# A change to a kernel

A Trainium2 kernel in raw Bass. Each change is traced through the code before it is run; then its result is given, and at the end why.

## The inputs

From the reference program:

~~~python
D_MODEL = 1024
BATCH = 1
SEQ = 512
DEPTH = 1
CHUNK = 64
N_MEM = 256
A_HEADS = 8
A_HEAD_DIM = 64
A_WIDTH = A_HEADS * A_HEAD_DIM
DECAY_LORA = 64
AAA_LORA = 64
GATE_LORA = 128
LNX_EPS = 64e-5
B_BLOCKS = 8
B_WIDTH = 512
B_BLOCK_DIM = B_WIDTH // B_BLOCKS
B_CONV = 4
LRU_C = 8.0
X_HEADS = 4
X_HEAD_DIM = D_MODEL // X_HEADS
D_FF = 2816
FFN_CONV = 3
NORM_EPS = 1e-6
RWKV_COLS = 3 * A_WIDTH + DECAY_LORA + AAA_LORA + GATE_LORA
P_IN = RWKV_COLS + 2 * B_WIDTH + 2 * D_MODEL
DEPTH_2 = 2
DEEPNORM_ALPHA = (2 * DEPTH_2) ** 0.25
DEEPNORM_BETA = (8 * DEPTH_2) ** -0.25
LN_EPS = 1e-5
RMS_EPS = 1e-6
NUM_BUCKETS = 32
REL_MAX_DIST = 2048
REL_HEADS = 4
GDN_HEADS = 6
GDN_DK = 128
GDN_DV = 128
GDN_CONV = 4
GDN_CHUNK = 64
GDN_QK = GDN_HEADS * GDN_DK
GDN_V = GDN_HEADS * GDN_DV
SWA_CONFIGS = ((128, 1), (512, 4), (2048, 16))
SWA_GROUPS = len(SWA_CONFIGS)
SWA_HEADS = 4
SWA_HEAD_DIM = 64
SWA_BLOCK = 128
SWA_QKV = SWA_GROUPS * SWA_HEADS * SWA_HEAD_DIM
DIFF_HEADS = 4
def setup_inputs(seed=0):
    out = dict(first_inputs(seed))
    for name, value in second_inputs(seed + 1).items():
        if name != "x":
            out[name + "_2"] = value
    return out
def setup_inputs(seed=0):
    import zlib
    import numpy as np
    out = dict(_drawn_inputs(seed))
    spreads = {}
    factors = {'k_k': 8.0,
     'k_a': 2.711,
     'lnx_g': 3.281,
     'lnx_b': 8.0,
     'conv_b_b': 3.028,
     'b_rg_a': 8.0,
     'b_rg_x': 8.0,
     'norm_x_g': 8.0,
     'norm_mem_g': 6.599,
     'ffn_conv_b': 4.787,
     'rel_bias_2': 4.539,
     'gdn_norm_w_2': 5.49,
     'diff_lambda_2': 8.0,
     'diff_norm_w_2': 6.988,
     'gla_w_gate_2': 3.25,
     'gla_b_gate_2': 8.0,
     'gla_norm_w_2': 7.445,
     'ffn_conv_b_2': 6.484}
    for name, (base, spread) in spreads.items():
        noise = np.random.default_rng([zlib.crc32(name.encode()), seed]).standard_normal(out[name].shape)
        drawn = base * np.exp(spread * noise) if base else spread * noise
        out[name] = jnp.asarray(drawn.astype(out[name].dtype))
    for name, factor in factors.items():
        out[name] = (out[name] * factor).astype(out[name].dtype)
    return out
~~~

## The kernel

This version passes the check below. Parts that the changes do not touch are left out, as marked.

~~~python
from contextlib import ExitStack, contextmanager
import math
import numpy as np
import concourse.bass as bass
from concourse import mybir
F32 = mybir.dt.float32
F32R = mybir.dt.float32r
ALU = mybir.AluOpType
ACT = mybir.ActivationFunctionType
AX_X = mybir.AxisListType.X
P = 128
S, D = 512, 1024
NT, ND = S // P, D // P
# ... lines 14 to 23 left out
GDN_HEADS, GDN_CONV = 6, 4
SWA_GROUPS, SWA_HEADS, SWA_DIM = 3, 4, 64
SWA_DIL = 4
# ... lines 27 to 32 left out
RAW, SPLIT, CHUNK = 3, 4, 8 * P
BANKS = 6
G0_W, G1_W, TZ_W = 516, 256, 896
# ... lines 36 to 51 left out
    at = np.cumsum([0] + [len(x) for x in parts])
# ... lines 53 to 56 left out
class Steps:
    def __init__(self, eng, sem):
        self.eng, self.sem, self.n = eng, sem, 0
    def __call__(self, ins):
        ins.then_inc(self.sem, 1)
        self.n += 1
    def wait(self):
        self.eng.wait_ge(self.sem, self.n)
    def one(self, ins):
        self(ins)
        self.wait()
STAGES = [0]
@contextmanager
def stage(nc, *names):
    STAGES[0] += 1
    sems = [nc.alloc_semaphore(f"{name}_{STAGES[0]}") for name in names]
    with nc.Block(no_gpsimd_drain=True) as block:
        yield (block, *sems)
    nc.clear_and_free_semaphores(sems)
    nc.all_engine_barrier(sem_only=True)
@contextmanager
def Memory(nc):
    with ExitStack() as stack:
        def tensor(name, *shape, dtype=F32):
            STAGES[0] += 1
            return stack.enter_context(nc.sbuf_tensor(f"{name}_{STAGES[0]}", list(shape), dtype))
        yield tensor
# ... lines 84 to 87 left out
    def at(self, name, kb, *shape, dtype=F32):
        STAGES[0] += 1
        return self.nc.alloc_sbuf_tensor_at(f"{name}_{STAGES[0]}", list(shape), dtype,
                                            offset=self.base + int(kb * 1024))
    @contextmanager
    def above(self, kb):
        STAGES[0] += 1
        with self.nc.sbuf_tensor(f"below_{STAGES[0]}", [P, self.base - self.nc.sbuf_base + int(kb * 1024)],
                                 mybir.dt.uint8):
            yield
# ... lines 98 to 100 left out
        self.raw = [mem(f"w_raw{i}", P, CHUNK) for i in range(RAW)]
        self.high = [mem(f"w_high{i}", P, CHUNK, dtype=F32R) for i in range(SPLIT)]
        self.low = [mem(f"w_low{i}", P, CHUNK, dtype=F32R) for i in range(SPLIT)]
        self.landed = [nc.alloc_semaphore(f"w_landed{i}") for i in range(RAW)]
        self.used, self.high_done, self.low_done = (nc.alloc_semaphore(f"w_{n}") for n in ("used", "high", "low"))
        self.free = [nc.alloc_semaphore(f"bank_free{i}") for i in range(BANKS)]
        self.source, self.order, self.after, self.unit, self.groups = [], {}, {}, {}, {}
# ... lines 108 to 134 left out
        self.after[name, n] = len(self.source)
# ... lines 136 to 143 left out
        self.after[name, g] = len(self.source)
# ... lines 145 to 184 left out
    def end(self, name):
        return self.finish[name]
    def ahead(self, name, n):
        return self.after[name, n] + SPLIT
    def wait(self, eng, name, n):
        eng.wait_ge(self.used, self.after[name, n])
    def bank(self, PS, *key):
        return PS[self.unit[key] % BANKS]
    def freed(self, ins, *key):
        return ins.then_inc(self.free[self.unit[key] % BANKS], 1)
    def evacuated(self, eng, *key):
        u = self.unit[key]
        eng.wait_ge(self.free[u % BANKS], u // BANKS + 1)
    def emptied(self, eng, name, blocks):
        for n in range(max(0, blocks - BANKS), blocks):
            self.evacuated(eng, name, n)
# ... lines 201 to 204 left out
    def sums(self, pe, PS, name, group, high, low, ready=None):
# ... lines 206 to 211 left out
        first = 8 * group[0][1]
# ... lines 213 to 229 left out
        first, blocks, tiles = self.groups[name][g]
# ... lines 231 to 248 left out
        self.nc, self.x, self.gain, self.high, self.low = nc, x, gain, high, low
        self.S = {n: R[prefix + n] for n in FOLD}
        self.sq, self.acc, self.rstd, self.var = sq, acc, rstd, var
# ... lines 252 to 276 left out
    def act_rstd(self, act, C):
        act.wait_ge(self.S["var_ok"], 1)
        self.nc.scalar.activation(self.rstd[:], self.var, ACT.Ln, bias=C["rms_eps"][:, 0:1]).then_inc(
            self.S["rstd_ok"], 1)
        act.wait_ge(self.S["rstd_ok"], 1)
        self.nc.scalar.activation(self.rstd[:], self.rstd[:], ACT.Exp, scale=-0.5).then_inc(self.S["rstd_ok"], 1)
# ... lines 283 to 285 left out
        self.nc, self.x, self.ready, self.gain, self.bias, self.high, self.low = nc, x, ready, gain, bias, high, low
        self.S = {n: R[prefix + n] for n in LN}
        self.minus_gain = minus_gain
        a = arena
        self.sq = [a.at("ln_sq", 8, P, 512), a.at("ln_sq", 10, P, 512)]
        self.sum, self.squares = a.at("ln_sum", 12, P, 512), a.at("ln_squares", 14, P, 512)
        self.rstd, self.mean = a.at("ln_rstd", 0, P, 512), a.at("ln_mean", 2, P, 512)
# ... lines 293 to 386 left out
def region(nc, *names):
    STAGES[0] += 1
    sems = [nc.alloc_semaphore(f"{name}_{STAGES[0]}") for name in names]
    with nc.Block(no_gpsimd_drain=True) as block:
        yield block, dict(zip(names, sems, strict=True))
    nc.clear_and_free_semaphores(sems)
    nc.all_engine_barrier(sem_only=True)
def split_high(nc, act, src, high, k, done):
    nc.scalar.activation(high[:, k, :], src[:, k, :], ACT.Copy).then_inc(done, 1)
def split_low(nc, dve, src, high, low, k, high_done, done):
    dve.wait_ge(high_done, k + 1)
    nc.vector.tensor_tensor(low[:, k, :], src[:, k, :], high[:, k, :].bitcast(F32), ALU.subtract).then_inc(done, 1)
def trios(blocks):
    return [[(n, 0) for n in blocks[0:3]]] + [[(n, 0)] for n in blocks[3:]]
# ... lines 401 to 403 left out
def normalise(nc, C, PS, src, dst, gain, width=S, bias=None, eps=NORM_EPS, scratch=None, final=None):
    centred = dst if bias is not None else src
    final = dst if final is None else final
# ... lines 407 to 409 left out
        rstd = mem("rstd", P, width)
# ... lines 411 to 450 left out
    groups = [(a, min(a + 4, heads)) for a in range(0, heads, 4)]
# ... lines 452 to 594 left out
                            ins = nc.vector.tensor_scalar(dst, src, it["scale"], None, ALU.mult)
                        else:
                            ins = nc.vector.scalar_tensor_tensor(dst, src, it["scale"], bias, ALU.mult, ALU.add)
# ... lines 598 to 643 left out
    last = taps.shape[1] - 1
# ... lines 645 to 652 left out
def project(nc, W, PS, name, src, evac):
    who, emit = evac
    blocks, width = len(W.groups[name]), src.shape[2]
    with stage(nc, "high_ok", "low_ok", "own") as (block, high_ok, low_ok, own), Memory(nc) as mem:
        high, low = [mem(n, P, src.shape[1], width, dtype=F32R) for n in ("act_high", "act_low")]
        @block.sync
        def _(sp):
            W.load(sp, W.end(name) + SPLIT + RAW)
        @block.tensor
        def _(pe):
            for group in W.groups[name]:
                W.sums(pe, PS, name, group, high, low, low_ok if group == W.groups[name][0] else None)
# ... lines 665 to 693 left out
        high, low = [mem(n, P, ND, src.shape[2], dtype=F32R) for n in ("act_high", "act_low")]
        @block.sync
        def _(sp):
            W.load(sp, W.end(name) + SPLIT + RAW)
        @block.tensor
        def _(pe):
            pe.wait_ge(low_ok, ND)
            for g in range(len(W.groups[name])):
                W.sums_rows(pe, PS, name, g, lambda t, k, j: t[:, k, chunk(j)], high, low)
# ... lines 703 to 717 left out
        def _(dve):
            W.split_low(dve, W.first(name) + SPLIT)
            for k in range(ND):
                split_low(nc, dve, src, high, low, k, high_ok, low_ok)
            for g in range(len(W.groups[name])):
                W.split_low(dve, W.ahead(name, g))
def mixer_projection(nc, C, W, PS, h, M, PXY):
    with stage(nc, "mixed", "high_ok", "low_ok", "own") as (block, mixed, high_ok, low_ok, own), Memory(nc) as mem:
        high, low = (mem(n, P, ND, S, dtype=F32R) for n in ("act_high", "act_low"))
        raw = [mem(f"raw{i}", P, S) for i in range(2)]
        diff = mem("diff", P, S)
        blocks = len(W.groups["mix_in"])
        @block.sync
        def _(sp):
            W.load(sp, W.end("mix_in") + SPLIT + RAW)
        @block.tensor
        def _(pe):
            for n, group in enumerate(W.groups["mix_in"]):
                W.sums(pe, PS, "mix_in", group, high, low, low_ok if n == 0 else None)
        @block.scalar
        def _(act):
# ... lines 739 to 741 left out
            for n in range(blocks):
# ... lines 743 to 746 left out
                dst = raw[n % 2][:] if n < RWKV_BLOCKS else PXY[:, n - RWKV_BLOCKS, :]
# ... lines 748 to 778 left out
        def _(pe):
            for k in range(NB):
                pe.wait_ge(conv, k + 1)
                nc.tensor.matmul(PS[2 * k][:], C["w_rg_a"][:, k, :], xb[:, k, :], start=True, stop=True)
                nc.tensor.matmul(PS[2 * k + 1][:], C["w_rg_x"][:, k, :], xb[:, k, :], start=True,
                                 stop=True).then_inc(gates, 1)
# ... lines 785 to 833 left out
def rwkv_prepare(nc, C, PS, M, LD, CU, KN, BV):
    r, k, v = (M[:, 4 * i:4 * i + 4, :] for i in range(3))
    with stage(nc, "squashed", "lora", "act_done", "dve_done", "head_sums", "own_v") as (
# ... lines 837 to 839 left out
        scaled = mem("scaled", P, S)
# ... lines 841 to 874 left out
                steps(nc.vector.tensor_tensor_scan(CU[:, n, :], C["restart"][:], LD[:, n, :], 0.0, ALU.mult, ALU.add))
# ... lines 876 to 884 left out
def rwkv_chunk(nc, C, PS, M, LD, CU, KN, BV, ST, Y, n):
# ... lines 886 to 888 left out
    with Memory(nc) as mem:
# ... lines 890 to 894 left out
        with stage(nc, "exponent", "expd", "own_v", "own_a") as (block, exponent, expd, own_v, own_a), \
# ... lines 896 to 898 left out
            end = CU[:, :, n * P + P - 1:n * P + P].broadcast_to([P, NA, P])
# ... lines 900 to 949 left out
            def _(act):
                for i, dst in enumerate((VT, KET, BET)):
                    act.wait_ge(turned, i + 1)
                    nc.scalar.activation(dst[:], PS[5 + i][:], ACT.Copy).then_inc(rows_ready, 1)
                act.wait_ge(rows_ready, 3)
# ... lines 955 to 1018 left out
def rwkv_finish(nc, C, PS, M, Y):
    r, k, v = (M[:, 4 * i:4 * i + 4, :] for i in range(3))
    with stage(nc, "gated", "mean", "var", "bonus", "dve_done", "act_done", "own_v") as (
            block, gated, mean, var, bonus, dve_done, act_done, own_v), Memory(nc) as mem:
        rk, sq, rstd = mem("rk", P, NA, S), mem("sq", P, NA, S), mem("rstd", P, NA, S)
# ... lines 1024 to 1056 left out
        def _(dve):
# ... lines 1058 to 1065 left out
            for j in range(NA):
                ins = nc.vector.tensor_tensor(Y[:, j, :], Y[:, j, :], PS[j][:], ALU.subtract)
# ... lines 1068 to 1078 left out
            ins.then_inc(dve_done, 1)
# ... lines 1080 to 1085 left out
            for j in range(NA):
                steps(nc.vector.scalar_tensor_tensor(Y[:, j, :], Y[:, j, :], C["lnx_b"][:, j:j + 1], v[:, j, :],
                                                     ALU.add, ALU.add))
            steps.wait()
# ... lines 1090 to 1174 stand in the diff
    q, k, v = (QKV[:, H * i:H * i + H, t] for i in range(3))
    groups = [(0, 4), (4, H)]
    with Memory(nc) as mem:
# ... lines 1178 to 1184 left out
            def _(pe):
                for h in range(H):
                    nc.tensor.matmul(bank(PS, 0, h), C["pick"][:, h, :], GAM[:, t], start=True, stop=True)
                    nc.tensor.matmul(bank(PS, 2, h), C["pick"][:, h, :], BETA[:, t], start=True, stop=True)
                nc.tensor.matmul(PS[4][:, 0:H], GAM[:, t], C["ident"][0:H, 0:H], start=True, stop=True)
                nc.tensor.matmul(PS[4][:, H:2 * H], BETA[:, t], C["ident"][0:H, 0:H], start=True,
                                 stop=True).then_inc(spread, 1)
# ... lines 1192 to 1250 left out
                steps.one(nc.vector.tensor_tensor(MT[:], MT[:], C["before"][:, None, :].broadcast_to([P, H, P]), ALU.mult))
# ... lines 1252 to 1303 left out
        def _(pe):
            for n in range(2):
                last = nc.tensor.matmul(PS[n][:], C["gla_gate"][:, chunk(n)], GD[:], start=True, stop=True)
            last.then_inc(projected, 1)
# ... lines 1308 to 1328 left out
                steps(nc.vector.tensor_tensor_scan(CU[:, n, :], C["restart"][:], z[:, n, :], 0.0, ALU.mult, ALU.add))
            steps.wait()
def gla_chunk(nc, C, PS, Q, K, V, CU, ST, O, n):
# ... lines 1332 to 1334 left out
    with Memory(nc) as mem:
# ... lines 1336 to 1375 left out
        with stage(nc, "sums", "read", "kept", "state") as (block, sums, read, kept, state):
# ... lines 1377 to 1401 left out
            def _(act):
                act.wait_ge(sums, 2)
                nc.scalar.activation(KER[:], PS[1][:, 0:2 * P], ACT.Copy).then_inc(read, 1)
# ... lines 1405 to 1411 left out
            def _(dve):
                dve.wait_ge(sums, 1)
                for g in range(2):
                    ins = nc.vector.tensor_tensor(AT[:, g::2, :], PS[4 * g][:, 0:2 * P].rearrange(
                        "p (h t) -> p h t", t=P), C["until"][:, None, :].broadcast_to([P, 2, P]), ALU.mult)
                ins.then_inc(kept, 1)
                dve.wait_ge(sums, 4)
                for j in range(2):
# ... lines 1420 to 1426 stand in the diff
        rs = mem("rs", P, heads, S)
# ... lines 1428 to 1434 stand in the diff
                    act.wait_ge(summed, b - 1)
                nc.scalar.activation(sq[b % 2][:], O[:, b, :], ACT.Square).then_inc(squared, 1)
                if b:
                    act.wait_ge(summed, b)
                    steps(nc.scalar.activation(rs[:, b - 1, :], PS[(b - 1) % 4][:], ACT.Ln, bias=C["rms_eps"][:, 0:1]))
            act.wait_ge(summed, heads)
# ... lines 1441 to 1443 left out
            for b in range(heads):
                nc.scalar.activation(rs[:, b, :], rs[:, b, :], ACT.Exp, scale=-0.5).then_inc(rstd_ok, 1)
        @block.tensor
        def _(pe):
            for b in range(heads):
                pe.wait_ge(squared, b + 1)
                if b >= 4:
                    pe.wait_ge(own_a, b - 3)
                nc.tensor.matmul(PS[b % 4][:], C["mean_head"][:], sq[b % 2][:], start=True, stop=True).then_inc(summed, 1)
# ... lines 1453 to 1462 left out
def load(nc, items):
    with stage(nc, "landed") as (block, landed):
        @block.sync
        def _(sp):
            for dst, src in items[0::2]:
                sp.dma_start(dst, src).then_inc(landed, 16)
            sp.wait_ge(landed, 16 * len(items))
        @block.scalar
        def _(act):
            for dst, src in items[1::2]:
                act.dma_start(dst, src).then_inc(landed, 16)
def score_biases(nc, C, PS, A, scratch):
    _, at = one_hot_positions()
    L = scratch.shape[2]
    with Memory(nc) as mem:
        table, rep, hot = mem("table", 33, SWA_HEADS), mem("rep", 33, SWA_HEADS, P), mem("hot", 33, L)
        rows = mem("rows", P, SWA_HEADS, L)
# ... lines 1480 to 1490 left out
            def _(dve):
                nc.vector.memset(table[32:33, :], MASKED).then_inc(filled, 1)
                dve.wait_ge(landed, 32)
                dve.wait_ge(filled, 1)
                nc.vector.tensor_copy(rep[:], table[:, :, None].broadcast_to([33, SWA_HEADS, P])).then_inc(filled, 1)
# ... lines 1496 to 1513 left out
def bias_cuts(scratch, G0, G12, TZ):
    _, at = one_hot_positions()
    long = scratch.shape[2]
    near, far = [], []
# ... lines 1518 to 1524 left out
def diff_lambda(nc, C, PS, lp):
    with stage(nc, "products", "sums", "expd") as (block, products, sums, expd), Memory(nc) as mem:
# ... lines 1527 to 1537 left out
        def _(pe):
            pe.wait_ge(products, 1)
            nc.tensor.matmul(PS[0][:, 0:2], C["ones"][0:64, :], prod[:], start=True, stop=True).then_inc(sums, 1)
        @block.scalar
        def _(act):
            act.wait_ge(sums, 1)
            nc.scalar.activation(e[:], PS[0][:, 0:2], ACT.Exp).then_inc(expd, 1)
# ... lines 1545 to 1547 left out
        def _(dve):
            for t in tensors:
                nc.vector.memset(t, 0.0).then_inc(cleared, 1)
            dve.wait_ge(cleared, len(tensors))
def residual_region(nc, C, W, PS, A, x, o, keep):
    high_o, low_o = (A.at(n, kb, P, ND, S, dtype=F32R) for n, kb in (("o_high", 72), ("o_low", 88)))
    high, low = (A.at(n, kb, P, ND, S, dtype=F32R) for n, kb in (("x_high", 104), ("x_low", 120)))
    FH, FL = (A.at(n, kb, P, NF, S, dtype=F32R) for n, kb in (("f_high", 16), ("f_low", 60)))
    g = [A.at("gate", kb, P, S) for kb in (0, 2)]
# ... lines 1557 to 1572 stand in the diff
                W.sums(pe, PS, "co", group, high_o, low_o, R["o_low"])
            W.sums(pe, PS, "ffn_in", W.groups["ffn_in"][0], high, low, R["low_ok"])
            ffn_norm.pe(pe, C)
            for group in W.groups["ffn_in"][1:]:
# ... lines 1577 to 1601 stand in the diff
            for k in range(ND):
                split_high(nc, act, o, high_o, k, R["o_high"])
# ... lines 1604 to 1609 left out
            for i in range(NF):
                W.split_high(act, W.ahead("ffn_in", 2 * i))
                act.wait_ge(R["gate_ready"], i + 1)
                nc.scalar.activation(g[i % 2][:], g[i % 2][:], ACT.Gelu_apprx_tanh).then_inc(R["act_ready"], 1)
                W.split_high(act, W.ahead("ffn_in", 2 * i + 1))
                act.wait_ge(R["product"], i + 1)
                nc.scalar.activation(FH[:, i, :], g[i % 2][:], ACT.Copy).then_inc(R["f_high"], 1)
            for n in range(ND):
# ... lines 1618 to 1646 stand in the diff
            W.split_low(dve, W.first("co") + SPLIT)
            for k in range(ND):
# ... lines 1649 to 1653 left out
            def product_low(i):
                dve.wait_ge(R["f_high"], i + 1)
                nc.vector.tensor_tensor(FL[:, i, :], g[i % 2][:], FH[:, i, :].bitcast(F32),
                                        ALU.subtract).then_inc(R["f_low"], 1)
# ... lines 1658 to 1664 left out
            for i in range(NF):
# ... lines 1666 to 1670 left out
                if i >= 2:
                    dve.wait_ge(R["f_low"], i - 1)
                causal_conv(nc, steps, g[i % 2][:], raw[:], taps[:, i, :], bias[:, i:i + 1],
                            S).then_inc(R["gate_ready"], 1)
# ... lines 1675 to 1681 left out
                dve.wait_ge(R["act_ready"], i + 1)
                nc.vector.tensor_tensor(g[i % 2][:], g[i % 2][:], val[:], ALU.mult).then_inc(R["product"], 1)
            product_low(NF - 1)
            for n in range(ND):
                add_to_x("ffn_out", n)
# ... lines 1687 to 1711 stand in the diff
                ffn_norm.pool(pool, k)
            for k in range(ND - 1):
                last_norm.pool(pool, k)
def layer_region(nc, C, W, PS, A, x, O, layer, odd=None, out=None):
    mixed, ffn_in, ffn_out = ("even_out", "odd_out")[layer], f"ffn_in_{layer}", f"ffn_out_{layer}"
    high_o, low_o = (A.at(n, kb, P, 8, S, dtype=F32R) for n, kb in (("o_high", 72), ("o_low", 88)))
    high, low = (A.at(n, kb, P, ND, S, dtype=F32R) for n, kb in (("x_high", 104), ("x_low", 120)))
    FH, FL = (A.at(n, kb, P, NF, S, dtype=F32R) for n, kb in (("f_high", 16), ("f_low", 60)))
    g, val = [A.at("gate", kb, P, S) for kb in (0, 2)], A.at("val", 4, P, S)
    taps, bias = C["ffn_conv_w2"][:, layer, :, :], C["ffn_conv_b2"][:, layer, :]
    with region(nc, "o_high", "o_low", "act_ready", "product", "f_high", "f_low", "own", "biases", "gd",
# ... lines 1723 to 1728 left out
        def _(sp):
            W.load(sp, (W.end("gla_v") if odd else W.end(ffn_out)) + SPLIT + RAW)
            if out is not None:
                for k in range(ND):
                    sp.wait_ge(R["b_x_final"], k + 1)
                    sp.dma_start(out[:, k, :], x[:, k, :]).then_inc(R["stored"], 16)
                sp.wait_ge(R["stored"], 16 * ND)
# ... lines 1736 to 1765 left out
        def _(act):
# ... lines 1767 to 1796 left out
            def rows(name, dst):
# ... lines 1798 to 1803 left out
            for n in range(8):
                W.split_high(act, W.ahead("gla_qkr", n))
                W.wait(act, "gla_qkr", n)
                W.freed(nc.scalar.activation(odd["QKR"][:, n, :], W.bank(PS, "gla_qkr", n)[:], ACT.Copy,
                                             scale=64 ** -0.5 if n < 2 else 1.0), "gla_qkr", n)
# ... lines 1809 to 1859 left out
                nc.vector.tensor_tensor(g[i % 2][:], g[i % 2][:], val[:], ALU.mult).then_inc(R["product"], 1)
# ... lines 1861 to 1881 left out
ONE = lambda blocks: [[(n, 0)] for n in range(blocks)]
PROJECTIONS = [
# ... lines 1884 to 1890 stand in the diff
    ("odd_out", trios(range(8))), ("ffn_in_1", trios(range(2 * NF))), ("ffn_out_1", deep_blocks()),
]
CONSTANTS = [
# ... lines 1894 to 1896 left out
    ("w0", (P, NA)), ("a0", (P, NA)), ("k_k", (P, NA)), ("k_a", (P, NA)), ("r_k", (P, NA)), ("lnx_g", (P, NA)),
    ("lnx_b", (P, NA)), ("conv_b_w", (P, NB, B_CONV)), ("conv_b_b", (P, NB)),
# ... lines 1899 to 1905 stand in the diff
    ("ffn_conv_w2", (P, 2, 2 * NF, FFN_CONV)), ("ffn_conv_b2", (P, 2, 2 * NF)),
    ("ln_g", (P, 4, ND)), ("ln_b", (P, 4, ND)),
]
def derive(nc, A, C, mem):
# ... lines 1910 to 1934 stand in the diff
        W = Weights(nc, keep, PROJECTIONS, A)
        x = keep("x", P, ND, S)
        C, items = {}, [(x[:], A["x"])]
# ... lines 1938 to 1944 left out
        E = Arena(nc)
# ... lines 1946 to 1948 left out
        def add_to(t, factor=1.0):
# ... lines 1950 to 1954 left out
        with Memory(nc) as mem:
            h, YB, Y = mem("h", P, ND, S), mem("y_b", P, NB, S), mem("y_a", P, NA, S)
            normalise(nc, C, PS, x, h, C["norm_mix_g"])
            with Memory(nc) as rw:
                M = rw("mixed", P, RWKV_BLOCKS, S)
                with Memory(nc) as m2:
                    PXY = m2("pxy", P, 2 * NB, S)
# ... lines 1962 to 1966 left out
                LD, CU = x[:, 0:NA, :], x[:, NA:2 * NA, :]
# ... lines 1968 to 1996 left out
        with E.above(64), Memory(nc) as mem:
# ... lines 1998 to 2002 left out
            raw = o[:, :, 0:NMEM]
# ... lines 2004 to 2009 left out
            for hd in range(X_HEADS):
                for t in range(NT):
# ... lines 2012 to 2016 left out
                        "values": [lambda part, hd=hd, j=j: v[:, 2 * hd + part, j, :] for j in range(2)],
                        "parts": 2, "out": (0, P, o[:, 2 * hd:2 * hd + 2, chunk(t)]),
# ... lines 2019 to 2033 stand in the diff
            for hd in range(SWA_HEADS):
                b, o = hd // 2, slice(64 * (hd % 2), 64 * (hd % 2) + 64)
                for r in range(SWA_DIL):
                    items.append({
# ... lines 2038 to 2043 left out
                        "values": [lambda part, j=j, b=b, o=o: vs[:, b, j, o] for j in range(NT)] + [
                            lambda part, g=g, b=b, r=r, o=o: vs[:, 2 * g + b, r, o] for g in (1, 2)],
# ... lines 2046 to 2063 stand in the diff
        layer_region(nc, C, W, PS, E, x, OE, 0, odd={
            "qk": qk, "vd": vd, "QKR": QKR, "vg": vg, "GD": GD, "biases": far})
        with E.above(82), Memory(nc) as m2:
# ... lines 2067 to 2081 left out
        with E.above(82), Memory(nc) as m2:
            CU, ST = m2("cu", P, 2, S), m2("state", P, 2, P)
# ... lines 2084 to 2091 left out
        layer_region(nc, C, W, PS, E, x, OD, 1, out=out)
# ... lines 2093 to 2130 left out
def kernel(**inputs):
# ... lines 2132 to 2146 left out
        "swa_qk": tiled(even[:, 3072 + g:3072 + g + 1536]), "swa_v": tiled(even[:, 3072 + g + 1536:]),
        "gdn_in": tiled(even[:, 0:3072]), "w_ba": rows_of(even[:, 3072:3072 + g]),
# ... lines 2149 to 2155 left out
        "gdn_conv": taps(I["gdn_conv_w_2"][0]),
# ... lines 2157 to 2175 left out
    arrays, A = {}, {}
    for name, v in a.items():
        arrays[f"in_{name}_dram"] = np.ascontiguousarray(v)
        A[name] = nc.dram_tensor(f"in_{name}_dram", v.shape, F32, kind="ExternalInput").ap()
# ... lines 2180 to 2185 left out
~~~

## The check

Each version is built for the chip and then run in the instruction-level simulator with its race detector on. The run must end, and the outputs must be finite and agree with the reference within bounds. A version can fail by a data race, a semaphore race, a deadlock, NaN or inf, wrong values, a read of memory that it has not written, or a refusal by the build. The simulator fills memory that was never written with NaN and refuses most reads of bytes that still belong to an earlier tile.

## Change 1, to the kernel above

~~~diff
--- before.py
+++ after.py
@@ -1090,85 +1090,6 @@
             steps.one(nc.vector.tensor_tensor(Y[:], Y[:], G[:], ALU.mult))
 def bank(PS, base, h):
     return PS[base + h // 4][:, chunk(h % 4)]
-def conv_silu_normalise(nc, C, PS, QKV):
-    H = GDN_HEADS
-    with stage(nc, "conved", "silu", "squared", "summed", "rstd", "own_v", "own_a") as (
-            block, conved, silu, squared, summed, rstd_ok, own_v, own_a), Memory(nc) as mem:
-        buf = [mem(f"conv{i}", P, S) for i in range(2)]
-        sq = [mem(f"sq{i}", P, S) for i in range(2)]
-        rs = mem("rs", P, 2 * H, S)
-        @block.vector
-        def _(dve):
-            steps = Steps(dve, own_v)
-            for b in range(3 * H):
-                if b >= 2:
-                    dve.wait_ge(silu, b - 1)
-                causal_conv(nc, steps, buf[b % 2][:], QKV[:, b, :], C["gdn_conv"][:, b, :], None, S).then_inc(conved, 1)
-            for b in range(2 * H):
-                dve.wait_ge(rstd_ok, b + 1)
-                steps(nc.vector.scalar_tensor_tensor(QKV[:, b, :], QKV[:, b, :], (P ** -0.5 if b < H else 1.0),
-                                                     rs[:, b, :], ALU.mult, ALU.mult))
-            steps.wait()
-        @block.scalar
-        def _(act):
-            steps = Steps(act, own_a)
-            for b in range(3 * H):
-                act.wait_ge(conved, b + 1)
-                nc.scalar.activation(QKV[:, b, :], buf[b % 2][:], ACT.Silu).then_inc(silu, 1)
-            act.wait_ge(silu, 3 * H)
-            for b in range(2 * H):
-                if b >= 2:
-                    act.wait_ge(summed, b - 1)
-                nc.scalar.activation(sq[b % 2][:], QKV[:, b, :], ACT.Square).then_inc(squared, 1)
-                if b:
-                    act.wait_ge(summed, b)
-                    steps(nc.scalar.activation(rs[:, b - 1, :], PS[(b - 1) % 4][:], ACT.Ln, bias=C["rms_eps"][:, 0:1]))
-            act.wait_ge(summed, 2 * H)
-            steps(nc.scalar.activation(rs[:, 2 * H - 1, :], PS[(2 * H - 1) % 4][:], ACT.Ln, bias=C["rms_eps"][:, 0:1]))
-            steps.wait()
-            for b in range(2 * H):
-                nc.scalar.activation(rs[:, b, :], rs[:, b, :], ACT.Exp, scale=-0.5).then_inc(rstd_ok, 1)
-        @block.tensor
-        def _(pe):
-            for b in range(2 * H):
-                pe.wait_ge(squared, b + 1)
-                if b >= 4:
-                    pe.wait_ge(own_a, b - 3)
-                nc.tensor.matmul(PS[b % 4][:], C["ones"][:], sq[b % 2][:], start=True, stop=True).then_inc(summed, 1)
-def gdn_gates(nc, C, PS, h, BETA, GAM):
-    H = GDN_HEADS
-    with stage(nc, "projected", "own_v", "own_a", "act_done", "dve_done") as (
-            block, projected, own_v, own_a, act_done, dve_done), Memory(nc) as mem:
-        z, e, na = mem("z", H, S), mem("e", H, S), mem("na", H, 1)
-        @block.tensor
-        def _(pe):
-            for i in range(2):
-                for k in range(ND):
-                    last = nc.tensor.matmul(PS[i][0:H, :], C["w_ba"][:, k, i * H:(i + 1) * H], h[:, k, :], start=k == 0,
-                                            stop=k == ND - 1)
-            last.then_inc(projected, 1)
-        @block.scalar
-        def _(act):
-            steps = Steps(act, own_a)
-            nc.scalar.activation(na[:], C["gdn_a_log"][:], ACT.Exp)
-            act.wait_ge(projected, 1)
-            nc.scalar.activation(BETA[:], PS[0][0:H, :], ACT.Sigmoid)
-            steps(nc.scalar.activation(z[:], PS[1][0:H, :], ACT.Identity, bias=C["gdn_dt"][:, 0:1]))
-            steps.wait()
-            steps.one(nc.scalar.activation(e[:], z[:], ACT.Abs))
-            nc.scalar.activation(e[:], e[:], ACT.Exp, scale=-1.0).then_inc(act_done, 1)
-            act.wait_ge(dve_done, 1)
-            nc.scalar.activation(e[:], e[:], ACT.Ln).then_inc(act_done, 1)
-        @block.vector
-        def _(dve):
-            steps = Steps(dve, own_v)
-            dve.wait_ge(act_done, 1)
-            nc.vector.tensor_scalar(e[:], e[:], 1.0, None, ALU.add).then_inc(dve_done, 1)
-            steps.one(nc.vector.tensor_scalar(z[:], z[:], 0.0, None, ALU.max))
-            dve.wait_ge(act_done, 2)
-            steps.one(nc.vector.tensor_tensor(z[:], z[:], e[:], ALU.add))
-            steps.one(nc.vector.tensor_scalar(z[:], z[:], na[:, 0:1], -1.0, ALU.mult, ALU.mult))
-            steps.one(nc.vector.tensor_tensor_scan(GAM[:], C["restart"][0:H, :], z[:], 0.0, ALU.mult, ALU.add))
 def gdn_chunk(nc, C, PS, QKV, BETA, GAM, ST, O, n):
     H = GDN_HEADS
     t = chunk(n)
@@ -1420,7 +1341,7 @@
                     nc.vector.scalar_tensor_tensor(ST[:, j, :], ST[:, j, :], gend[:, j:j + 1], PS[3][:, chunk(j)],
                                                    ALU.mult, ALU.add).then_inc(state, 1)
                 dve.wait_ge(state, 2)
-def head_norm(nc, C, PS, O, heads, gain, factor=1.0, gate=None):
+def head_norm(nc, C, PS, O, heads, gain, factor=1.0, gate=None, turn=True):
     with stage(nc, "squared", "summed", "rstd_ok", "scaled", "own_v", "own_a") as (
             block, squared, summed, rstd_ok, scaled, own_v, own_a), Memory(nc) as mem:
         sq = [mem(f"sq{i}", P, S) for i in range(2)]
@@ -1428,7 +1349,7 @@
         @block.scalar
         def _(act):
             steps = Steps(act, own_a)
-            if gate is not None:
+            if gate is not None and turn:
                 nc.scalar.activation(gate, gate, ACT.Silu)
             for b in range(heads):
                 if b >= 2:
@@ -1557,16 +1478,19 @@
     val, raw = A.at("val", 4, P, S), A.at("raw", 6, P, S)
     sq, acc, rstd = [A.at("sq", kb, P, S) for kb in (8, 10)], A.at("acc", 12, P, S), A.at("rstd", 14, P, S)
     sq2, acc2, rstd2 = [A.at("sq2", kb, P, S) for kb in (8, 10)], A.at("acc2", 12, P, S), keep["rstd"]
-    qk, vs, QKVZ = keep["qk"], keep["vs"], keep["QKVZ"]
+    qk, vs, QKVZ, BETA, GAM = keep["qk"], keep["vs"], keep["QKVZ"], keep["BETA"], keep["GAM"]
+    buf, square = [A.at("conv", kb, P, S) for kb in (2, 4)], [A.at("square", kb, P, S) for kb in (8, 10)]
+    rs = A.at("head_rs", 92, P, GDN_HEADS, S)
+    z, e, na = A.at("z", 8, GDN_HEADS, S), A.at("e", 10, GDN_HEADS, S), A.at("na", 12, GDN_HEADS, 1)
     taps, bias = C["ffn_conv_w"], C["ffn_conv_b"]
-    six = [list(range(2 * i, 2 * i + 2)) for i in range(3)]
-    with region(nc, "o_high", "o_low", "gate_ready", "act_ready", "product", "f_high", "f_low", "scaled", "value_ok",
+    with region(nc, "o_high", "o_low", "gate_ready", "conved", "silu", "squared", "summed", "sum_read", "head_ln",
+                "head_rstd", "head_scaled", "gates", "gates_scaled", "gate_act", "gate_dve", "act_ready", "product", "f_high", "f_low", "scaled", "value_ok",
                 "own", "biases", "final", "cols", "cols_ok", *FOLD, *(f"last_{n}" for n in FOLD)) as (block, R):
         ffn_norm = Fold(nc, R, "", x, C["norm_ffn_g"], high, low, sq, acc, rstd, PS[6][:])
         last_norm = Fold(nc, R, "last_", x, C["norm_final_g"], high, low, sq2, acc2, rstd2, PS[7][:])
         @block.sync
         def _(sp):
-            W.load(sp, W.end("gdn_in") + SPLIT + RAW)
+            W.load(sp, W.end("swa_v") + SPLIT + RAW)
         @block.tensor
         def _(pe):
             for group in W.groups["co"]:
@@ -1577,25 +1501,37 @@
                 W.sums(pe, PS, "ffn_in", group, high, low)
             for group in W.groups["ffn_out"]:
                 W.sums(pe, PS, "ffn_out", group, FH, FL, R["f_low"])
-            W.sums(pe, PS, "swa_qk", W.groups["swa_qk"][0], high, low, R["last_low_ok"])
+            W.sums(pe, PS, "gdn_in", W.groups["gdn_in"][0], high, low, R["last_low_ok"])
             last_norm.pe(pe, C)
-            for group in W.groups["swa_qk"][1:4]:
+            for i, group in enumerate(W.groups["gdn_in"][1:]):
+                W.sums(pe, PS, "gdn_in", group, high, low)
+                for b in (0, 1) if i == 0 else (i + 1,) if i < 5 else (i,) if 6 <= i < 12 else ():
+                    pe.wait_ge(R["squared"], b + 1)
+                    if b >= 2:
+                        pe.wait_ge(R["sum_read"], b - 1)
+                    nc.tensor.matmul(PS[6 + b % 2][:], C["ones"][:], square[b % 2][:], start=True,
+                                     stop=True).then_inc(R["summed"], 1)
+            pe.wait_ge(R["sum_read"], 2 * GDN_HEADS)
+            for i in range(2):
+                o6 = slice(i * GDN_HEADS, (i + 1) * GDN_HEADS)
+                for k in range(ND):
+                    out = PS[6 + i][0:GDN_HEADS, :]
+                    nc.tensor.matmul(out, C["ba_high"][:, k, o6], high[:, k, :], start=k == 0, stop=False)
+                    nc.tensor.matmul(out, C["ba_high"][:, k, o6], low[:, k, :], start=False, stop=False)
+                    gates = nc.tensor.matmul(out, C["ba_low"][:, k, o6], high[:, k, :], start=False, stop=k == ND - 1)
+            gates.then_inc(R["gates"], 1)
+            for group in W.groups["swa_qk"]:
                 W.sums(pe, PS, "swa_qk", group, high, low)
-            pe.wait_ge(R["last_rstd_ok"], 2)
             by_token = rstd2[:].rearrange("p (i r) -> p r i", r=SWA_DIL)
+            pe.wait_ge(R["gates_scaled"], 2)
             for t in range(NT):
                 nc.tensor.matmul(PS[6][:, t:t + 1], rstd2[0:1, chunk(t)], C["ones"][0:1, 0:1], start=True, stop=True)
                 turn = nc.tensor.matmul(PS[6][:, NT + t:NT + t + 1], by_token[0:1, t, :], C["ones"][0:1, 0:1],
                                         start=True, stop=True)
             turn.then_inc(R["cols"], 1)
-            for group in W.groups["swa_qk"][4:]:
-                W.sums(pe, PS, "swa_qk", group, high, low)
             W.sums_rows(pe, PS, "swa_v", 0, lambda t, k, j: t[:, k, chunk(j)], high, low)
-            for gr in (1, 2):
-                W.sums_rows(pe, PS, "swa_v", gr, lambda t, k, j: t[:, k, :].rearrange(
-                    "p (i r) -> p r i", r=SWA_DIL)[:, j, :], high, low)
-            for group in W.groups["gdn_in"]:
-                W.sums(pe, PS, "gdn_in", group, high, low)
+            W.sums_rows(pe, PS, "swa_v", 1, lambda t, k, j: t[:, k, :].rearrange(
+                "p (i r) -> p r i", r=SWA_DIL)[:, j, :], high, low)
         @block.scalar
         def _(act):
             W.split_high(act, W.first("co") + SPLIT)
@@ -1618,29 +1554,77 @@
                 W.split_high(act, W.ahead("ffn_out", n))
                 W.evacuated(act, "ffn_out", n)
                 last_norm.act(act, n)
+            W.split_high(act, W.ahead("gdn_in", 0))
+            last_norm.act_rstd(act, C)
+            def head_rstd(a, b):
+                act.wait_ge(R["sum_read"], b)
+                if a:
+                    act.wait_ge(R["head_scaled"], a)
+                nc.scalar.activation(rs[:], rs[:], ACT.Ln, bias=C["rms_eps"][:, 0:1]).then_inc(R["head_ln"], 1)
+                act.wait_ge(R["head_ln"], a // GDN_HEADS + 1)
+                nc.scalar.activation(rs[:], rs[:], ACT.Exp, scale=-0.5).then_inc(R["head_rstd"], 1)
+            def read_sum(b):
+                act.wait_ge(R["summed"], b + 1)
+                if b >= GDN_HEADS:
+                    act.wait_ge(R["head_scaled"], b - GDN_HEADS + 1)
+                nc.scalar.activation(rs[:, b % GDN_HEADS, :], PS[6 + b % 2][:], ACT.Copy).then_inc(R["sum_read"], 1)
+            for n in range(24):
+                W.split_high(act, W.ahead("gdn_in", n))
+                if n < 3 * GDN_HEADS:
+                    act.wait_ge(R["conved"], n + 1)
+                    nc.scalar.activation(QKVZ[:, n, :], buf[n % 2][:], ACT.Silu).then_inc(R["silu"], 1)
+                else:
+                    W.evacuated(act, "gdn_in", n)
+                    nc.scalar.activation(QKVZ[:, n, :], QKVZ[:, n, :], ACT.Silu).then_inc(R["silu"], 1)
+                if 10 <= n < 16:
+                    read_sum(n - 4)
+                if n < 2 * GDN_HEADS:
+                    act.wait_ge(R["silu"], n + 1)
+                    if n >= 2:
+                        act.wait_ge(R["summed"], n - 1)
+                    nc.scalar.activation(square[n % 2][:], QKVZ[:, n, :], ACT.Square).then_inc(R["squared"], 1)
+                if 3 <= n < 9:
+                    read_sum(n - 3)
+                if n == 8:
+                    head_rstd(0, GDN_HEADS)
+                if n == 15:
+                    head_rstd(GDN_HEADS, 2 * GDN_HEADS)
             W.split_high(act, W.ahead("swa_qk", 0))
-            last_norm.act_rstd(act, C)
-            for n in range(1, 6):
+            nc.scalar.activation(na[:], C["gdn_a_log"][:], ACT.Exp)
+            act.wait_ge(R["gates_scaled"], 1)
+            nc.scalar.activation(BETA[:], BETA[:], ACT.Sigmoid)
+            act.wait_ge(R["gates_scaled"], 2)
+            nc.scalar.activation(z[:], z[:], ACT.Identity, bias=C["gdn_dt"][:, 0:1]).then_inc(R["gate_act"], 1)
+            act.wait_ge(R["gate_act"], 1)
+            nc.scalar.activation(e[:], z[:], ACT.Abs).then_inc(R["gate_act"], 1)
+            act.wait_ge(R["gate_act"], 2)
+            nc.scalar.activation(e[:], e[:], ACT.Exp, scale=-1.0).then_inc(R["gate_act"], 1)
+            W.split_high(act, W.ahead("swa_qk", 1))
+            act.wait_ge(R["gate_dve"], 1)
+            nc.scalar.activation(e[:], e[:], ACT.Ln).then_inc(R["gate_act"], 1)
+            for n in range(2, 12):
                 W.split_high(act, W.ahead("swa_qk", n))
             act.wait_ge(R["cols"], 1)
             nc.scalar.activation(keep["cols"][:], PS[6][:, 0:2 * NT], ACT.Copy).then_inc(R["cols_ok"], 1)
-            for dst, src in keep["biases"]:
+            act.wait_ge(R["gate_dve"], 5)
+            for dst, src in keep["biases"][0]:
                 act.dma_start(dst, src).then_inc(R["biases"], 16)
-            for n in range(6, 12):
-                W.split_high(act, W.ahead("swa_qk", n))
             act.wait_ge(R["cols_ok"], 1)
-            for gr in range(3):
+            for gr, (first, blocks, tiles) in enumerate(W.groups["swa_v"]):
                 W.split_high(act, W.ahead("swa_v", gr))
                 W.wait(act, "swa_v", gr)
-                for t in range(NT):
+                if gr:
+                    for dst, src in keep["biases"][1]:
+                        act.dma_start(dst, src).then_inc(R["biases"], 16)
+                for t in range(tiles):
                     c = t if gr == 0 else NT + t
                     W.freed(nc.scalar.activation(
-                        vs[:, 2 * gr:2 * gr + 2, t, :],
-                        W.bank(PS, "swa_v", gr, t)[:, 0:2 * P].rearrange("p (n f) -> p n f", f=P), ACT.Copy,
+                        vs[:, first:first + blocks, t, :],
+                        W.bank(PS, "swa_v", gr, t)[:, 0:blocks * P].rearrange("p (n f) -> p n f", f=P), ACT.Copy,
                         scale=keep["cols"][:, c:c + 1]), "swa_v", gr, t)
-            for n in range(24):
-                W.split_high(act, W.ahead("gdn_in", n))
-            act.wait_ge(R["biases"], 16 * len(keep["biases"]))
+            for t in range(NT):
+                W.evacuated(act, "swa_v", 1, t)
+            act.wait_ge(R["biases"], 16 * 3 * SWA_HEADS)
         @block.vector
         def _(dve):
             steps = Steps(dve, R["own"])
@@ -1687,25 +1671,61 @@
                 if n:
                     last_norm.dve(dve, n - 1)
             last_norm.dve(dve, ND - 1)
-            W.split_low(dve, W.ahead("swa_qk", 0))
+            W.split_low(dve, W.ahead("gdn_in", 0))
             dve.wait_ge(R["last_rstd_ok"], 2)
             def scaled_to(t, name, n):
                 W.split_low(dve, W.ahead(name, n))
                 W.wait(dve, name, n)
-                W.freed(nc.vector.tensor_tensor(t[:, n, :], W.bank(PS, name, n)[:], rstd2[:], ALU.mult), name, n)
-            for n in range(12):
-                scaled_to(qk, "swa_qk", n)
-            for gr in range(3):
+                W.freed(nc.vector.tensor_tensor(t, W.bank(PS, name, n)[:], rstd2[:], ALU.mult), name, n)
+            def scale_head(b):
+                dve.wait_ge(R["head_rstd"], b // GDN_HEADS + 1)
+                nc.vector.scalar_tensor_tensor(QKVZ[:, b, :], QKVZ[:, b, :], P ** -0.5 if b < GDN_HEADS else 1.0,
+                                               rs[:, b % GDN_HEADS, :], ALU.mult, ALU.mult).then_inc(
+                    R["head_scaled"], 1)
+            for n in range(24):
+                if n < 3 * GDN_HEADS:
+                    scaled_to(raw[:], "gdn_in", n)
+                    W.evacuated(dve, "gdn_in", n)
+                    if n >= 2:
+                        dve.wait_ge(R["silu"], n - 1)
+                    causal_conv(nc, steps, buf[n % 2][:], raw[:], C["gdn_conv"][:, n, :], None, S).then_inc(
+                        R["conved"], 1)
+                else:
+                    scaled_to(QKVZ[:, n, :], "gdn_in", n)
+                if n in (10, 11, 12, 17, 18, 19):
+                    b = 2 * (n - 10) if n < 13 else GDN_HEADS + 2 * (n - 17)
+                    scale_head(b)
+                    scale_head(b + 1)
+            dve.wait_ge(R["last_sq_ok"], ND)
+            W.split_low(dve, W.ahead("swa_qk", 0))
+            dve.wait_ge(R["gates"], 1)
+            nc.vector.tensor_tensor(BETA[:], PS[6][0:GDN_HEADS, :], rstd2[0:GDN_HEADS, :], ALU.mult).then_inc(
+                R["gates_scaled"], 1)
+            nc.vector.tensor_tensor(z[:], PS[7][0:GDN_HEADS, :], rstd2[0:GDN_HEADS, :], ALU.mult).then_inc(
+                R["gates_scaled"], 1)
+            dve.wait_ge(R["gate_act"], 3)
+            nc.vector.tensor_scalar(e[:], e[:], 1.0, None, ALU.add).then_inc(R["gate_dve"], 1)
+            scaled_to(qk[:, 0, :], "swa_qk", 0)
+            nc.vector.tensor_scalar(z[:], z[:], 0.0, None, ALU.max).then_inc(R["gate_dve"], 1)
+            scaled_to(qk[:, 1, :], "swa_qk", 1)
+            dve.wait_ge(R["gate_act"], 4)
+            dve.wait_ge(R["gate_dve"], 2)
+            nc.vector.tensor_tensor(z[:], z[:], e[:], ALU.add).then_inc(R["gate_dve"], 1)
+            dve.wait_ge(R["gate_dve"], 3)
+            nc.vector.tensor_scalar(z[:], z[:], na[:, 0:1], -1.0, ALU.mult, ALU.mult).then_inc(R["gate_dve"], 1)
+            dve.wait_ge(R["gate_dve"], 4)
+            nc.vector.tensor_tensor_scan(GAM[:], C["restart"][0:GDN_HEADS, :], z[:], 0.0, ALU.mult,
+                                         ALU.add).then_inc(R["gate_dve"], 1)
+            for n in range(2, 12):
+                scaled_to(qk[:, n, :], "swa_qk", n)
+                if n < 2 + ND:
+                    k = n - 2
+                    nc.vector.scalar_tensor_tensor(x[:, k, :], x[:, k, :], C["norm_final_g"][:, k:k + 1], rstd2[:],
+                                                   ALU.mult, ALU.mult).then_inc(R["final"], 1)
+            for gr in range(2):
                 W.split_low(dve, W.ahead("swa_v", gr))
-            for n in range(24):
-                scaled_to(QKVZ, "gdn_in", n)
-                if n < ND:
-                    if n == 0:
-                        dve.wait_ge(R["last_sq_ok"], ND)
-                    nc.vector.scalar_tensor_tensor(x[:, n, :], x[:, n, :], C["norm_final_g"][:, n:n + 1], rstd2[:],
-                                                   ALU.mult, ALU.mult).then_inc(R["final"], 1)
             dve.wait_ge(R["final"], ND)
-            W.evacuated(dve, "gdn_in", 23)
+            W.emptied(dve, "swa_qk", 12)
         @block.gpsimd
         def _(pool):
             for k in range(ND - 1):
@@ -1884,7 +1904,7 @@
     ("mix_in", ONE(22)), ("mix_gate_a", ONE(8)), ("branch_a", ONE(8)), ("mix_gate_b", ONE(8)), ("branch_b", ONE(8)),
     ("mix_out", ONE(8)), ("cq", ONE(8)), ("ck", ONE(8)), ("cv", [(0, 4, 2), (4, 4, 2)], "rows"),
     ("co", trios(range(8))), ("ffn_in", trios(range(2 * NF))), ("ffn_out", deep_blocks()),
-    ("swa_qk", trios(range(12))), ("swa_v", [(2 * g, 2, NT) for g in range(3)], "rows"), ("gdn_in", ONE(24)),
+    ("gdn_in", trios(range(24))), ("swa_qk", ONE(12)), ("swa_v", [(0, 2, NT), (2, 4, NT)], "rows"),
     ("even_out", trios(range(8))), ("ffn_in_0", trios(range(2 * NF))), ("ffn_out_0", deep_blocks()),
     ("diff_qk", trios(range(8))), ("diff_v", [(0, 4, NT)], "rows"), ("gla_qkr", ONE(8)),
     ("gla_v", [(0, 4, NT)], "rows"),
@@ -1899,7 +1919,7 @@
     ("b_rg_a", (P, NB)), ("b_rg_x", (P, NB)), ("lru_lambda", (P, NB)),
     ("norm_x_g", (P, ND)), ("norm_mem_g", (P, ND)), ("norm_ffn_g", (P, ND)), ("norm_final_g", (P, ND)),
     ("ffn_conv_w", (P, NF, FFN_CONV)), ("ffn_conv_b", (P, NF)),
-    ("gdn_conv", (P, 3 * GDN_HEADS, GDN_CONV)), ("w_ba", (P, ND, 2 * GDN_HEADS)), ("gdn_a_log", (GDN_HEADS, 1)),
+    ("gdn_conv", (P, 3 * GDN_HEADS, GDN_CONV)), ("gdn_a_log", (GDN_HEADS, 1)),
     ("gdn_dt", (GDN_HEADS, 1)), ("gdn_norm", (P, 1)),
     ("diff_lp", (64, 4)), ("diff_norm", (P, 1)), ("gla_b", (P, 2)),
     ("gla_norm", (P, 1)),
@@ -1910,25 +1930,30 @@
     C["rms_eps"], C["ln_eps"], C["over_half"] = mem("rms_eps", P, 1), mem("ln_eps", P, 1), mem("over_half", P, P)
     C["minus_g"] = mem("minus_g", P, 4, ND)
     C["gd_high"], C["gd_low"] = (mem(n, P, ND, 16, dtype=F32R) for n in ("gd_high", "gd_low"))
+    C["ba_high"], C["ba_low"] = (mem(n, P, ND, 2 * GDN_HEADS, dtype=F32R) for n in ("ba_high", "ba_low"))
     with stage(nc, "filled", "high_ok", "landed") as (block, filled, high_ok, landed), Memory(nc) as m2:
-        w_gd = m2("w_gd", P, ND, 16)
+        w_gd, w_ba = m2("w_gd", P, ND, 16), m2("w_ba", P, ND, 2 * GDN_HEADS)
         @block.sync
         def _(sp):
             sp.dma_start(w_gd[:], A["w_gd"]).then_inc(landed, 16)
+            sp.dma_start(w_ba[:], A["w_ba"]).then_inc(landed, 16)
         @block.scalar
         def _(act):
-            act.wait_ge(landed, 16)
+            act.wait_ge(landed, 32)
             nc.scalar.activation(C["gd_high"][:], w_gd[:], ACT.Copy).then_inc(high_ok, 1)
+            nc.scalar.activation(C["ba_high"][:], w_ba[:], ACT.Copy).then_inc(high_ok, 1)
         @block.vector
         def _(dve):
             nc.vector.memset(C["rms_eps"][:], RMS_EPS).then_inc(filled, 1)
             nc.vector.memset(C["ln_eps"][:], LN_EPS).then_inc(filled, 1)
             nc.vector.memset(C["over_half"][:], 2.0 / D).then_inc(filled, 1)
             nc.vector.tensor_scalar(C["minus_g"][:], C["ln_g"][:], -1.0, None, ALU.mult).then_inc(filled, 1)
-            dve.wait_ge(high_ok, 1)
+            dve.wait_ge(high_ok, 2)
             nc.vector.tensor_tensor(C["gd_low"][:], w_gd[:], C["gd_high"][:].bitcast(F32),
                                     ALU.subtract).then_inc(filled, 1)
-            dve.wait_ge(filled, 5)
+            nc.vector.tensor_tensor(C["ba_low"][:], w_ba[:], C["ba_high"][:].bitcast(F32),
+                                    ALU.subtract).then_inc(filled, 1)
+            dve.wait_ge(filled, 6)
 def build(nc, A, out, scratch):
     with Memory(nc) as keep, ExitStack() as banks:
         PS = [banks.enter_context(nc.psum_tensor(f"bank{i}", [P, 512], F32)) for i in range(8)]
@@ -2019,15 +2044,16 @@
                     })
             attention(nc, C, PS, items, NMEM, v)
         qk, vs, QKVZ = E.at("swa_qk", 68, P, 12, S), E.at("swa_v", 92, P, 6, NT, P), E.at("qkvz", 16, P, 24, S)
-        G0, G12 = E.at("g0_bias", 1, P, SWA_HEADS, G0_W), E.at("g12_bias", 64, P, SWA_HEADS, 2, P)
+        BETA, GAM = E.at("beta", 64, GDN_HEADS, S), E.at("gam", 66, GDN_HEADS, S)
+        G0, G12 = E.at("g0_bias", 1, P, SWA_HEADS, G0_W), E.at("g12_bias", 104, P, SWA_HEADS, 2, P)
         TZ = E.at("full_bias", 66, P, SWA_HEADS, TZ_W)
         near, far = bias_cuts(scratch, G0, G12, TZ)
         residual_region(nc, C, W, PS, E, x, o, {
-            "biases": near,
+            "biases": (near[0::3], near[1::3] + near[2::3]), "BETA": BETA, "GAM": GAM,
             "qk": qk, "vs": vs, "QKVZ": QKVZ, "rstd": E.at("rstd_last", 14, P, S),
             "cols": E.at("rstd_cols", 0, P, 2 * NT)})
         OE = E.at("o_even", 0, P, 8, S)
-        with E.above(104), Memory(nc) as m2:
+        with E.above(108), Memory(nc) as m2:
             OB = OE[:, 6:8, :].rearrange("p k (i r) -> p k i r", r=SWA_DIL)
             cls = qk[:].rearrange("p k (i r) -> p k i r", r=SWA_DIL)
             items = []
@@ -2046,18 +2072,15 @@
                         "out": (o.start, 64, OB[o, b, :, r]),
                     })
             attention(nc, C, PS, items, S + 2 * P, vs)
-        BETA, GAM = E.at("beta", 64, GDN_HEADS, S), E.at("gam", 66, GDN_HEADS, S)
         with E.above(68), Memory(nc) as m2:
             ST = m2("state", P, GDN_HEADS, P)
             C["pick"] = m2("pick", GDN_HEADS, GDN_HEADS, P)
             C["level_mask"] = m2("level_mask", P, LEVELS, P)
             load(nc, [(C["pick"][:], A["pick"]), (C["level_mask"][:], A["level_mask"])])
-            gdn_gates(nc, C, PS, x, BETA, GAM)
-            conv_silu_normalise(nc, C, PS, QKVZ)
             clear(nc, [ST[:]])
             for n in range(NT):
                 gdn_chunk(nc, C, PS, QKVZ, BETA, GAM, ST, OE, n)
-            head_norm(nc, C, PS, OE, GDN_HEADS, C["gdn_norm"], gate=QKVZ[:, 18:24, :])
+            head_norm(nc, C, PS, OE, GDN_HEADS, C["gdn_norm"], gate=QKVZ[:, 18:24, :], turn=False)
         OD = E.at("o_odd", 0, P, 8, S)
         qk, vd = E.at("diff_qk", 16, P, 8, S), E.at("diff_v", 32, P, 4, NT, P)
         QKR, vg, GD = E.at("gla_qkr", 40, P, 8, S), E.at("gla_v", 56, P, 4, NT, P), E.at("g_d", 64, 16, S)
~~~

### Trace

1. The hunks in order.
 - `conv_silu_normalise` and `gdn_gates` go.
 - `head_norm` gains `turn`.
 - `residual_region`: new buffers `conv` at 2 and 4 KB, `square` at 8 and 10, `head_rs` at 92, `z`/`e`/`na` at 8/10/12; about a dozen new semaphores; new PE, ACT and DVE schedules using PS[6] and PS[7].
 - `PROJECTIONS`: `gdn_in` comes first, as trios; `swa_qk` becomes ONE; `swa_v` becomes two groups.
 - `CONSTANTS` drops `w_ba`; `derive` makes `ba_high`/`ba_low`.
 - `build`: BETA/GAM are placed earlier, G12 moves from 64 to 104, `above(104)` becomes 108, and the removed calls disappear.

2. `derive`: two DMAs add 16 each, ACT waits 32, `high_ok` reaches 2, and DVE waits 2 before both subtractions. `filled` gets 4+2 = 6 and is waited at 6. `C["w_ba"]` is read only in removed `gdn_gates`. Both new tiles are fully written before the region.

3. Arena ranges in KB: FH 16–60, FL 60–104, x_high 104–120, x_low 120–136. QKVZ is 16–64, BETA 64–66, GAM 66–68, qk 68–92, and vs and `head_rs` both 92–104. Could QKVZ or `head_rs` be written while `ffn_out` still reads FH/FL? PE issues `gdn_in` after `ffn_out`, and matmuls complete in order per the Trainium skill's TensorE page. The first QKVZ write follows `conved`, which follows evacuation of block 0. The reads are over.

4. Low arena. `buf` at 2 covers old g[1] and `buf` at 4 covers val. `square` shares 8–12 with `sq2`: the first Square follows `conved` 1, which DVE reaches only past `last_rstd_ok` 2, after the whole norm sum. `na` at 12 covers `acc2`, read by the norm matmul before that. These close.

5. Convolution pipeline. `scaled_to(raw[:], ...)` is followed by `W.evacuated(dve, ...)`, ordering DVE's read of raw after its own write. `buf[n % 2]` waits `silu >= n-1`, which is trip n-2's Silu. The next overwrite of raw is ordered after conv's reads by a chain through ACT: ACT waits `conved`, then its `W.split_high` of the next trip raises `high_done`, which DVE's `W.split_low` in `scaled_to` awaits before raw is written. The body of `causal_conv` is left out; its arguments match the removed call.

6. Can PE, ACT and DVE deadlock around the sums? The 22 groups put block i+3 at loop index i.
 - i=0: PE wants `squared` 2. ACT n=0,1 need blocks 0 and 1, in the trio.
 - i=1, b=2: `sum_read >= 1` comes from ACT n=3, which needs block 3 (done) and `summed` 2 (done).
 - i=4, b=5: `sum_read >= 4` comes from n=6, whose Square needs `summed` 5, made at i=3.
 - i=6, b=6: `sum_read` 5 comes from n=7, needing `summed` 6, made at i=4.
 - i=7, b=7: `sum_read` 6 comes from n=8, needing `summed` 7, made at i=6.

7. Second half, with `rs` reused.
 - i=8, b=8 (after block 11): needs `sum_read` 7, `read_sum(6)` at ACT n=10, placed before Square 10. It needs `head_scaled >= 1` from DVE n=10, after conv 10. That needs `head_rstd` 1, from ACT n=8. No cycle.
 - Square 10 then waits `summed` 9, which b=8 supplies.
 - i=11, b=11: `sum_read` 10 is ACT n=13, and `head_scaled` 4 is made at DVE n=11.
 - n=15: `read_sum(11)` needs `head_scaled` 6, made at DVE n=12; `head_rstd(6, 12)` gives `head_rstd` 2, which DVE n=17 awaits.
 Weight splitting at trip n needs PE only through block n, always already issued. No hang appears.

8. Data in that part. `read_sum(b)` overwrites `rs[b-6]` only after `head_scaled >= b-5`. Ln covers all six rows after `sum_read`; Exp waits `head_ln` 1 then 2. PS[6+b%2] is rewritten after `sum_read >= b-1`, i.e. b-2's read. `square[n%2]` waits `summed >= n-1`. PS[7] still holding the norm variance is no issue: ACT waits on the Ln's `rstd_ok` before any Square.

9. Gates. PE waits `sum_read` 12, then runs 24 matmuls per bank with start at k=0 and stop at the last; each bank holds one accumulation group. DVE reads each bank with one PSUM and one SBUF operand, legal. z overlaps `square[0]`, whose PE reads precede `gates`. Counts: ACT `gate_act` 1 Identity, 2 Abs, 3 Exp, 4 Ln; DVE `gate_dve` 1 add, 2 max, 3 add, 4 mult, 5 scan. Max follows `gate_act` 3, so Abs has read z. `na` precedes those ACT increments. ACT splits `swa_qk` 1 before waiting `gate_dve` 1, and DVE's need for that split comes after its increment of it; no cycle. The formula equals the old softplus and scan.

10. Columns: the PS[6] matmuls wait `gates_scaled` 2, after both bank reads. ACT waits `cols`, then `cols_ok` before using the scales.

11. G0 spans 1 to 9.06 KB, over conv, raw, `square[0]` and z. Its DMA follows `gate_dve` 5, after all DVE reads; ACT's own reads precede increments it has waited on. G12 at 104–108 lies on x_high: does PE still read that? The second batch is issued under `if gr:` after `W.wait(act, "swa_v", 1)`, the last group's use of weights and so its reads of high. That near alternates G0 and two G12 pieces per head rests in `bias_cuts`, left out; the total of 12 DMAs agrees with `16 * 3 * SWA_HEADS` under that order.

12. `swa_v`: group 1 has four blocks, width 512, one bank per tile; `vs[:, first:first + blocks, t, :]` matches four blocks of P. It joins groups that used the same dilated tokens and the same `NT + t` scale. vs over `head_rs`: DVE's last scale precedes the gate increments ACT awaited.

13. x's final scaling: DVE waits `last_sq_ok` ND, then k = 0..7 at n = 2..9, and `final` is waited at ND. PE order gdn_in, swa_qk, swa_v matches the list and `W.end("swa_v")`.

14. Build: BETA and GAM survive attention, since G12 left 64 and scratch starts above 108. `turn=False` matches gates turned at n=18..23. Attention scratch starts 4 KB higher; its total is in left-out lines and cannot be formed.

15. Weighing: no fault follows from printed lines. The riskiest new access is G12's DMA over x_high, closed by `W.wait(act, "swa_v", gr)`. Residual doubt lies in unseen `bias_cuts` order and attention space. The forecast is a pass.

Verdict before the run: it passes the check (chance of passing: 83 in 100).

### Result

The version passed the check. It also gave the right result on a Trainium2 chip.

## Why change 1 passed

A near version deadlocked:

~~~text
DeadlockException: Deadlock detected!
simulate(): machine quiescent with 12 timeline(s) still parked — deadlock:
  Core 0: PE waits for ACT, ACT waits for PE.
  Core 0: PE is stuck at I-10379 (Matmult, kernel.py:1512): sum_read_297 (Sem119) is 6 and must be >= 7. ACT I-11775 (Activation, kernel.py:1570) would add 1, but comes 2 instructions after I-11772, where ACT is stuck; 5 more instructions would add to it.
  Core 0: ACT is stuck at I-11772 (Activation, kernel.py:1583): summed_297 (Sem118) is 8 and must be >= 9. PE I-10379 (Matmult, kernel.py:1512) would add 1, but PE is stuck at it; 3 more instructions would add to it.
[cut]
~~~

From that version to this one:

~~~diff
--- before.py
+++ after.py
@@ -1577,4 +1577,6 @@
                     W.evacuated(act, "gdn_in", n)
                     nc.scalar.activation(QKVZ[:, n, :], QKVZ[:, n, :], ACT.Silu).then_inc(R["silu"], 1)
+                if 10 <= n < 16:
+                    read_sum(n - 4)
                 if n < 2 * GDN_HEADS:
                     act.wait_ge(R["silu"], n + 1)
@@ -1584,6 +1586,4 @@
                 if 3 <= n < 9:
                     read_sum(n - 3)
-                if 10 <= n < 16:
-                    read_sum(n - 4)
                 if n == 8:
                     head_rstd(0, GDN_HEADS)
~~~

The place that could most easily break is the ring between PE's head-sum matmuls and ACT's `read_sum`, which share PS[6] and PS[7]. PE, before sum b, waits `pe.wait_ge(R["sum_read"], b - 1)`; ACT, before Square n, waits `act.wait_ge(R["summed"], n - 1)`.

At n=10 Square 10 needs `summed` 9, which is the sum for b=8. That sum needs `sum_read` 7, which is `read_sum(6)`. Here `if 10 <= n < 16: read_sum(n - 4)` stands before the Square block, so ACT issues `read_sum(6)` first. It needs only `summed` 7 and `head_scaled` 1, and DVE gives the latter at n=10 once `head_rstd` is 1. PE then passes, `summed` reaches 9 and Square 10 goes on.

The near version had the same two lines after the Square block. Its message fits: PE stuck with `sum_read` 6, needing 7; ACT stuck with `summed` 8, needing 9; the activation that would add to `sum_read` comes 2 instructions after ACT's stuck one, which is the Square itself. ACT runs its queue in order, so the read could not overtake.

The rule comes from the code's waits, the skill's statement that ScalarE is strict FIFO, and the message.

The trace in hindsight. Step 7 decided it: `read_sum(6)` at ACT n=10 is "placed before Square 10", and `summed` 9 is then supplied by b=8. Those are the two values in the near version's message. Step 6's counts also hold: `sum_read` 4 from n=6, and 5 and 6 from n=7 and n=8.



Step 11 rested on `bias_cuts`, step 14 on the attention space and step 5 on the body of `causal_conv`, all left out. The pass settles, for this check, the split of the bias DMAs and the space; the chip run gave the right result as well.

To carry over. When two in-order engines hand buffers back and forth through semaphores, and a second pass reuses them with a different lag, check at the first trip of that pass that at least one of the two engines issues the release its partner needs before its own wait on that partner.
